# A change to a kernel

A Trainium2 kernel in raw Bass. Each change is traced through the code before it is run; then its result is given, and at the end why.

## The inputs

From the reference program:

~~~python
D_MODEL = 1024
BATCH = 1
SEQ = 1024
DEPTH = 1
CHUNK = 64
Q_BLOCK = 128
MIX_WIDTH = D_MODEL
MLA_HEADS = 4
QK_NOPE_DIM = 128
QK_ROPE_DIM = 64
V_HEAD_DIM = 128
Q_LORA_RANK = 256
KV_LORA_RANK = 128
MLA_WIDTH = MLA_HEADS * V_HEAD_DIM
POOL_WIDTH = MIX_WIDTH - MLA_WIDTH
POOL_WINDOWS = (2, 4, 8, 16)
POOL_GROUPS = len(POOL_WINDOWS)
POOL_GROUP_DIM = POOL_WIDTH // POOL_GROUPS
IN_COLS = Q_LORA_RANK + KV_LORA_RANK + QK_ROPE_DIM + POOL_WIDTH
D_FF = ((8 * D_MODEL + 3 * 256 - 1) // (3 * 256)) * 256
ROPE_THETA = 10000.0
EPS = 1e-6
SM_SCALE = (QK_NOPE_DIM + QK_ROPE_DIM) ** -0.5
N_MOD = 6
kernel_name = "hybrid_mla_pool_adaln_block"
_drawn_inputs = setup_inputs
def setup_inputs(seed: int = 0) -> dict:
    key = jax.random.key(seed)
    ks = jax.random.split(key, 24)
    f32 = jnp.float32
    nrm = lambda k, shape, s: jax.random.normal(k, shape, f32) * s
    gain = lambda k, shape: 1.0 + 0.05 * jax.random.normal(k, shape, f32)
    x = jax.random.normal(ks[0], (BATCH, SEQ, D_MODEL), f32)
    c = jax.random.normal(ks[1], (BATCH, D_MODEL), f32)
    offset = jax.random.randint(ks[2], (BATCH, 1), 0, 8192, dtype=jnp.int32)
    positions = offset + jnp.arange(SEQ, dtype=jnp.int32)[None, :]
    return {
        "x": x,
        "c": c,
        "positions": positions,
        "w_ada": nrm(ks[3], (DEPTH, D_MODEL, N_MOD * D_MODEL), 0.5 * D_MODEL ** -0.5),
        "b_ada": nrm(ks[4], (DEPTH, N_MOD * D_MODEL), 0.02),
        "g_mix": gain(ks[5], (DEPTH, D_MODEL)),
        "w_in": nrm(ks[6], (DEPTH, D_MODEL, IN_COLS), D_MODEL ** -0.5),
        "g_q": gain(ks[7], (DEPTH, Q_LORA_RANK)),
        "g_kv": gain(ks[8], (DEPTH, KV_LORA_RANK)),
        "w_uq": nrm(ks[9], (DEPTH, Q_LORA_RANK, MLA_HEADS, QK_NOPE_DIM + QK_ROPE_DIM), Q_LORA_RANK ** -0.5),
        "w_uk": nrm(ks[10], (DEPTH, KV_LORA_RANK, MLA_HEADS, QK_NOPE_DIM), KV_LORA_RANK ** -0.5),
        "w_uv": nrm(ks[11], (DEPTH, KV_LORA_RANK, MLA_HEADS, V_HEAD_DIM), KV_LORA_RANK ** -0.5),
        "w_pool": nrm(ks[12], (DEPTH, POOL_GROUPS, POOL_GROUP_DIM, POOL_GROUP_DIM), POOL_GROUP_DIM ** -0.5),
        "pool_scale": gain(ks[13], (DEPTH, POOL_WIDTH)),
        "w_o": nrm(ks[14], (DEPTH, MIX_WIDTH, D_MODEL), MIX_WIDTH ** -0.5),
        "g_ffn": gain(ks[15], (DEPTH, D_MODEL)),
        "w_gate": nrm(ks[16], (DEPTH, D_MODEL, D_FF), D_MODEL ** -0.5),
        "w_up": nrm(ks[17], (DEPTH, D_MODEL, D_FF), D_MODEL ** -0.5),
        "w_down": nrm(ks[18], (DEPTH, D_FF, D_MODEL), D_FF ** -0.5),
        "g_final": gain(ks[19], (D_MODEL,)),
    }
def setup_inputs(seed=0):
    import zlib
    import numpy as np
    out = dict(_drawn_inputs(seed))
    spreads = {}
    factors = {'g_mix': 5.294,
     'g_q': 8.0,
     'g_kv': 8.0,
     'w_uk': 2.846,
     'pool_scale': 5.703,
     'g_ffn': 3.862}
    for name, (base, spread) in spreads.items():
        noise = np.random.default_rng([zlib.crc32(name.encode()), seed]).standard_normal(out[name].shape)
        drawn = base * np.exp(spread * noise) if base else spread * noise
        out[name] = __import__('jax').numpy.asarray(drawn.astype(out[name].dtype))
    for name, factor in factors.items():
        out[name] = (out[name] * factor).astype(out[name].dtype)
    return out
~~~

## The kernel

This version passes the check below. Parts that the changes do not touch are left out, as marked.

~~~python
from contextlib import ExitStack
import numpy as np
import concourse.bass as bass
from concourse import mybir
ALU = mybir.AluOpType
ACT = mybir.ActivationFunctionType
AX = mybir.AxisListType
F32 = mybir.dt.float32
F32R = mybir.dt.float32r
BF16 = mybir.dt.bfloat16
I32 = mybir.dt.int32
P = 128
SEQ = 1024
D = 1024
KT = D // P
NT = SEQ // P
HALF = 512
HEADS = 4
NOPE = 128
ROPE = 64
RH = ROPE // 2
QR = 256
LAT = 128
VD = 128
TM = QR + LAT + ROPE
TMW = TM + ROPE
CHUNK = 64
GROUPS = 4
PADW = 16
DFF = 2816
FT = DFF // P
NC = FT // 2
EPS = 1e-6
SCALE = float((NOPE + ROPE) ** -0.5)
MASKED = -float(2.0 ** 100)
HI, LO = 0, 1
PASSES = ((HI, LO), (HI, HI), (LO, HI))
RSQRT_MAGIC = float(0x5F3759DF)
ROUND_MAGIC = float(3 * 2 ** 22)
N_ROWS = 48 + 8 + 8 + 4
ROW_MIX, ROW_FFN, ROW_POOL = 48, 56, 64
KB = 1024
def two_pi_parts():
    rest, parts = 2 * np.pi, []
    for _ in range(4):
        e = int(np.floor(np.log2(rest))) - 6
        part = float(np.floor(rest / 2.0 ** e) * 2.0 ** e)
        parts.append(part)
        rest -= part
    return parts + [float(np.float32(rest))]
def hybrid_block(nc, x, c, positions, w_ada, b_ada, g_mix, w_in, g_q, g_kv, w_uq, w_uk, w_uv,
# ... lines 52 to 55 left out
    nc.alloc_sbuf_tensor("arena", [P, (229344 - base) // 4], F32)
    def at(name, kb, shape, dt=F32):
        return nc.alloc_sbuf_tensor_at(name, shape, dt, offset=base + int(kb * KB))
    def sem(name):
        return enter(nc.semaphore(name))
    X = at("X", 0, [P, NT, D])
    PT = at("PT", 0, [P, 2, NT, HEADS, P], F32R)
    U = at("U", 0, [P, GROUPS, PADW + SEQ])
    UR = at("UR", 0, [P, GROUPS, PADW + SEQ], F32R)
    WIN = at("WIN", 16.25, [P, 2, PADW + SEQ])
    ropeK = at("ropeK", 16.25, [P, 2, NT, 2, RH])
    ropeQ = at("ropeQ", 16.25, [P, 2, HEADS, 2, RH])
    QRD = at("QRD", 18.25, [P, 2, HEADS, 2, ROPE])
    WP = at("WP", 24.5, [P, 2, GROUPS, P], F32R)
    WPraw = at("WPraw", 26.5, [P, GROUPS, P])
    HT = at("HT", 32, [P, 2, KT, SEQ], F32R)
    HTf = at("HTf", 64, [P, KT, SEQ])
    ADA0 = at("ADA0", 32, [P, 4, 4, HALF])
    QRAW = at("QRAW", 32, [P, NT, HEADS, ROPE])
    QN = at("QN", 40, [P, 2, 2, HALF], F32R)
    POOLHI = at("POOLHI", 64, [P, GROUPS, SEQ], F32R)
    QS = at("QS", 64, [P, HEADS, SEQ], F32R)
    WTM = at("WTM", 96, [P, 2, KT, TM], F32R)
    WTMraw = at("WTMraw", 110, [P, KT, TM])
    LT = at("LT", 96, [P, 3, 2, SEQ], F32R)
    PR = at("PR", 96, [P, HEADS, SEQ])
    WUV = at("WUV", 120, [P, 2, HEADS, VD], F32R)
    WUVraw = at("WUVraw", 122, [P, HEADS, VD])
    WU = at("WU", 124, [P, 2, 2, KT, P], F32R)
    WUraw = at("WUraw", 124, [P, 2, 2, KT, P])
    ADAS = at("ADAS", 124, [P, 4, 4, HALF])
# ... lines 87 to 89 left out
    WUQ = at("WUQ", 140, [P, 2, 2, HEADS, NOPE + ROPE], F32R)
    WUQraw = at("WUQraw", 146, [P, 2, HEADS, NOPE + ROPE])
    WUK = at("WUK", 152, [P, 2, HEADS, LAT], F32R)
    WUKraw = at("WUKraw", 152, [P, HEADS, NOPE])
    TMO = at("TMO", 156, [P, NT, TMW])
    JUNK = at("JUNK", 188, [P, SEQ])
    ACC = at("ACC", 172, [P, 2, HALF])
    OL = at("OL", 172, [P, 2, HALF], F32R)
    CKV = at("CKV", 176, [P, 2, NT, LAT], F32R)
    KRT = at("KRT", 184, [P, 2, SEQ], F32R)
    COS = at("COS", 192, [P, NT, RH])
    SIN = at("SIN", 193, [P, NT, RH])
    GQ = at("GQ", 194, [P, QR])
    GKV = at("GKV", 195, [P, LAT])
    ROWS = at("ROWS", 195.5, [P, P])
    ANG = at("ANG", 176, [P, NT, RH])
    TURN = at("TURN", 177, [P, NT, RH])
    SHALF = at("SHALF", 178, [P, NT, RH])
    SQUART = at("SQUART", 179, [P, NT, RH])
    SHROW = at("SHROW", 180, [P, 2, HALF])
# ... lines 110 to 120 left out
    MIX = [at("MIX0", 164, [P, HALF]), at("MIX1", 168, [P, HALF])]
    JUNK2 = at("JUNK2", 180, [P, SEQ])
    XN = at("XN", 184, [P, 2, D])
    ADA2 = at("ADA2", 180, [P, 2, 4, HALF])
    ACTS = at("ACTS", 96, [P, 4, 2, SEQ], F32R)
    WGU = at("WGU", 128, [P, 2, 2, 2, KT, P], F32R)
    WGUraw = at("WGUraw", 128, [P, 2, 2, 2, KT, P])
    WD = at("WD", 160, [P, 2, 2, D], F32R)
    WDraw = at("WDraw", 168, [P, 2, D])
    WD2 = at("WD2", 128, [P, 2, 2, D], F32R)
    WD2raw = at("WD2raw", 136, [P, 2, D])
    HID = at("HID", 176, [P, 2, HALF])
    IDENT = at("IDENT", 196, [P, P])
    ONES = at("ONES", 196.5, [P, P])
    MASKQ = at("MASKQ", 197, [P, P], BF16)
    MASKK = at("MASKK", 197.25, [P, P], BF16)
    o = 197.5
    def small(name, n, dt=F32):
        nonlocal o
        t = at(name, o, [P, n], dt)
        o += (4 * n + 31) // 32 * 32 / KB
        return t
    COLS = small("COLS", N_ROWS)
    MOD = small("MOD", 32)
    G1 = small("G1", KT)
    G2 = small("G2", KT)
    CT = small("CT", KT)
    CS = small("CS", KT)
    POSI = small("POSI", NT, I32)
    POSF = small("POSF", NT)
    FREQ = small("FREQ", RH)
    INV = small("INV", 16)
    SS = small("SS", 16)
    VAR = small("VAR", 16)
    RS = small("RS", 16)
    RT = small("RT", 16)
    RI = small("RI", 16, I32)
    VHALF = small("VHALF", 1)
    NEGM = small("NEGM", 32)
    SUM = small("SUM", 32)
    RSUM = small("RSUM", 32)
# ... lines 162 to 164 left out
    RS3 = small("RS3", NT)
    assert o <= 199.8
    GT1 = at("GT1", 199.8125, [P, D])
    GT2 = at("GT2", 203.8125, [P, D])
    PS = enter(nc.psum_tensor("PS", [P, 8, HALF], F32))
    names = """c_in rows_in pos_in freq_in gq_in gkv_in gt_in wp_in wuv_in wuq_in wuk_in gfin_in out_done
# ... lines 171 to 173 left out
        wu_hi wu_ready u_done u_out windowed pooled lt_T lt_hi lt_lo pool_hi pool_lo wp_hi wp_ready pm_done pm_y pm_hi pm_lo
        wuq_hi wuq_ready wukT wuk_hi wuk_ready wuv_hi wuv_ready
        qr_done qr_raw qr_rot qr_dup qr_T qr_hi qr_lo qn_done qn_hi qn_lo ql_done ql_hi ql_lo
        s_done negmax exp_done rsum p_norm p_T pt_hi pt_lo pv_done ol_hi ol_lo op_done y_hi y_lo
        wo_hi wo_ready mix_done mix_gated x_new ss2 rs2 xn2 t2 ev2 h2_hi h2_ready
        wgu_hi wgu_ready wd_fold wd_hi wd_ready gu_half silu hid act_hi act_ready
        d_bank d_free ss3 rs3 fin""".split()
    S = {n: sem(n) for n in names}
    x_in = [sem(f"x_in{t}") for t in range(NT)]
    sc1_in = [sem(f"sc1_in{i}") for i in range(4)]
    sh1_in = [sem(f"sh1_in{i}") for i in range(4)]
    ada_in = [sem(f"ada_in{i}") for i in range(2)]
    wtm_in = [sem(f"wtm_in{i}") for i in range(4)]
# ... lines 187 to 191 left out
    out_d = out.rearrange("b (t p) d -> (b t) p d", p=P)
# ... lines 193 to 199 left out
    DVE_CHUNKS = (2, 3, 4, 5, 6, 7, 8, 9, 10, 11)
    N_PIECES = 2 * len(DVE_CHUNKS)
    def ada_piece(j):
        if j < 4:
            return ADA0[:, j], sc1_in[j], 16
        ring = ADA1 if j < 8 else ADA2
        return ring[:, j % 2], ada_in[j % 2], 16 * ((j - 4) // 2 + 1)
    def ada_source(ch, kh):
        return ada_d[:, 4 * kh:4 * kh + 4, ch * HALF:(ch + 1) * HALF]
    def flat(ap):
        return ap.rearrange("p a b -> p (a b)")
    def tok(t):
        return slice(t * P, (t + 1) * P)
    def half(i):
        return slice(i * HALF, (i + 1) * HALF)
    BLOCKS = list(range(NT - 1, -1, -1))
    UNITS = [(n_, h, j0) for n_ in range(NT) for h in range(HEADS) for j0 in range(0, BLOCKS[n_] + 1, 4)]
    def units(n_, h):
        return [(q, j0, min(4, BLOCKS[n_] + 1 - j0)) for q, (a, b, j0) in enumerate(UNITS) if (a, b) == (n_, h)]
    def units_done(n_, h):
        return units(n_, h)[-1][0] + 1
    GORDER = list(range(GROUPS - 1, -1, -1))
# ... lines 222 to 224 left out
    def _(sp):
        def load_ada(j):
            buf, s, _ = ada_piece(j)
            if j == 4:
                sp.wait_ge(S["sh1_rows"], 1)
            elif j == 16:
                sp.wait_ge(S["t2"], NT)
            if j >= 4:
                sp.wait_ge(S["acc_done"], j - 1)
            sp.dma_start(buf, ada_source(DVE_CHUNKS[j // 2], j % 2)).then_inc(s, 16)
        sp.dma_start(CT[:], c.rearrange("b (p t) -> p (b t)", t=KT)).then_inc(S["c_in"], 16)
        def load_sh1(j):
            sp.dma_start(ADAS[:, j], ada_source(j // 2, j % 2)).then_inc(sh1_in[j], 16)
        def load_x(t):
            sp.dma_start(X[:, t, :], x_d[t]).then_inc(x_in[t], 16)
# ... lines 240 to 259 left out
        sp.wait_ge(S["gt_zero"], 1)
        sp.dma_start(GT1[0:1, :], b_ada[:, 2 * D:3 * D]).then_inc(S["gt_in"], 16)
        sp.dma_start(GT2[0:1, :], b_ada[:, 5 * D:6 * D]).then_inc(S["gt_in"], 16)
        def load_wu(i):
            g = GORDER[i]
            sp.dma_start(WUraw[:, i % 2, LO], win_d[:, :, TM + g * P:TM + (g + 1) * P]).then_inc(wu_in[i % 2], 16)
# ... lines 266 to 270 left out
        sp.wait_ge(S["t1"], NT)
        sp.dma_start(WPraw[:], w_pool.rearrange("l g c d -> c (l g) d")).then_inc(S["wp_in"], 16)
        load_ada(6)
        load_ada(7)
        sp.wait_ge(S["tm_done"], NT)
        sp.dma_start(WUVraw[:], w_uv.rearrange("l c h v -> c (l h) v")).then_inc(S["wuv_in"], 16)
        sp.wait_ge(S["acc_done"], 8)
        sp.dma_start(WUQraw[:], wuq_d).then_inc(S["wuq_in"], 16)
        sp.dma_start(WUKraw[:], w_uk.rearrange("l c h d -> c (l h) d")).then_inc(S["wuk_in"], 16)
        for i in (2, 3):
            sp.wait_ge(S["u_done"], 2 * (i - 1))
            load_wu(i)
        sp.wait_ge(S["ql_done"], 8)
        for i in range(4):
            sp.dma_start(WO0raw[:, 2 * i:2 * i + 2, :], wo_d[:, 2 * i:2 * i + 2, half(0)]).then_inc(wo_in[i], 16)
        for n_, tiles in ((4, (7, 6, 3, 2)), (NT, (5, 4))):
            sp.wait_ge(S["pv_done"], n_)
            for t in tiles:
# ... lines 289 to 298 left out
        def load_wgu(f, s):
            sp.dma_start(WGUraw[:, s, LO, 0], gate_d[:, :, bass.ds(f * P, P)]).then_inc(wgu_in[s], 16)
            sp.dma_start(WGUraw[:, s, LO, 1], up_d[:, :, bass.ds(f * P, P)]).then_inc(wgu_in[s], 16)
        def load_wd(i, buf=WDraw):
            sp.dma_start(buf[:], down_d[:, bass.ds(2 * i, 2), :]).then_inc(wd_in, 16)
# ... lines 304 to 307 left out
        load_wd(0)
        sp.dma_start(GT1[:], g_final.partition_broadcast(P)).then_inc(S["gfin_in"], 16)
        def chunk_loads(i):
            for s in range(2):
                sp.wait_ge(S["gu_half"], 4 * i + s + 3)
                load_wgu(2 * i + 2 + s, s)
            if not isinstance(i, int) or i > 0:
                sp.wait_ge(S["d_bank"], 16 * i)
                load_wd(i)
        for j in range(16, N_PIECES):
# ... lines 318 to 322 left out
        chunk_loads(NC - 2)
        sp.wait_ge(S["gu_half"], 4 * (NC - 1) + 3)
        sp.wait_ge(S["wd_fold"], NC - 1)
        load_wd(NC - 1, WD2raw)
        for t in range(NT):
            sp.wait_ge(S["fin"], t + 1)
            sp.dma_start(out_d[t], X[:, t, :]).then_inc(S["out_done"], 16)
        sp.wait_ge(S["out_done"], 16 * NT)
    @block.gpsimd
    def _(pool):
        n = 0
        def then(ins):
            nonlocal n
            n += 1
            ins.then_inc(S["pool_step"], 1)
            pool.wait_ge(S["pool_step"], n)
# ... lines 339 to 357 left out
        def wu_hi(g):
            pool.wait_ge(wu_in[g % 2], 16 * (g // 2 + 1))
            pool.tensor_scalar(flat(WU[:, g % 2, HI]), flat(WUraw[:, g % 2, LO]), 1.0, 0.0, ALU.mult, ALU.add).then_inc(S["wu_hi"], 1)
# ... lines 361 to 370 left out
        both = TMO[:, :, QR + LAT:TMW].rearrange("p t (c a d) -> p t c a d", c=2, a=2)
        def twice(ap):
            return ap.rearrange("p t (o d) -> p t o d", o=1).broadcast_to([P, NT, 2, RH])
# ... lines 374 to 423 left out
        def x_add(m, c_, t):
            pool.wait_ge(S["mix_gated"], m + 1)
            if c_ == 0:
                pool.wait_ge(x_in[t], 32)
            pool.tensor_tensor(X[:, t, half(c_)], X[:, t, half(c_)], MIX[m % 2][:], ALU.add).then_inc(S["x_new"], 1)
        for m, t in enumerate(BLOCKS):
            x_add(m, 0, t)
        def h2_hi(t):
            pool.wait_ge(S["ev2"], t + 1)
            pool.tensor_scalar(HT[:, HI, :, tok(t)], HTf[:, :, tok(t)], 1.0, 0.0, ALU.mult, ALU.add).then_inc(S["h2_hi"], 1)
        def wd_fold(i, buf=WDraw):
            pool.wait_ge(wd_in, 16 * i + 16)
            for r in range(2):
                ins = pool.tensor_tensor(buf[:, r], buf[:, r], GT2[:], ALU.mult)
            ins.then_inc(S["wd_fold"], 1)
# ... lines 439 to 444 left out
        pool.wait_ge(S["gt_ready"], 4)
        wd_fold(0)
        wd_fold(1)
        with pool.Fori(2, NC - 1) as i:
            wd_fold(i)
        wd_fold(NC - 1, WD2raw)
    @block.scalar
    def _(act):
        act.wait_ge(S["c_in"], 16)
        act.activation(CS[:], CT[:], ACT.Silu).then_inc(S["act_silu"], 1)
        act.wait_ge(S["ang_ready"], 1)
        act.activation(SHALF[:], ANG[:], ACT.Sin, scale=0.5)
        act.activation(SQUART[:], ANG[:], ACT.Sin, scale=0.25).then_inc(S["sin_ready"], 1)
        def squares1(t):
            act.wait_ge(x_in[t], 16)
            act.activation(JUNK[:], X[:, t, :], ACT.Square, accum_out=SS[:, t:t + 1]).then_inc(S["ss1"], 1)
            act.wait_ge(S["ss1"], t + 1)
        def modulate1(t):
            act.wait_ge(S["t1"], t + 1)
            act.wait_ge(S["modcols"], 1)
            for k in range(KT):
                last = act.activation(HTf[:, k, tok(t)], PS[:, 2 * (t % 2) + k // 4, (k % 4) * P:(k % 4 + 1) * P],
                                      ACT.Identity, scale=G1[:, k:k + 1], bias=MOD[:, k:k + 1])
            last.then_inc(S["hmod"], 1)
        def tm_out(t):
            act.wait_ge(S["tm_done"], t + 1)
            b = 4 + t % 2
            act.activation(TMO[:, t, 0:TM], PS[:, b, 0:TM], ACT.Copy)
            act.activation(JUNK2[:, 0:QR], PS[:, b, 0:QR], ACT.Square, accum_out=SS[:, t:t + 1])
            act.activation(JUNK2[:, QR:QR + LAT], PS[:, b, QR:QR + LAT], ACT.Square,
                           accum_out=SS[:, 8 + t:9 + t]).then_inc(S["tm_out"], 1)
            act.wait_ge(S["tm_out"], t + 1)
        squares1(0)
        act.wait_ge(S["sh1_rows"], 1)
        act.activation(SHROW[0:1], PS[0:1, 4:6, :], ACT.Copy).then_inc(S["sh1_out"], 1)
        for t in range(1, 4):
            squares1(t)
# ... lines 482 to 489 left out
        def u_out(i):
            g = GORDER[i]
            for hf in range(2):
                act.wait_ge(S["u_done"], 2 * i + hf + 1)
                act.activation(U[:, g, PADW + hf * HALF:PADW + (hf + 1) * HALF], PS[:, hf, :], ACT.Copy).then_inc(S["u_out"], 1)
        def lt_hi(t):
            act.wait_ge(S["lt_T"], t + 1)
            b = 2 + t % 2
            act.activation(LT[:, :, HI, tok(t)], PS[:, b, 0:3 * P].rearrange("p (k n) -> p k n", k=3), ACT.Copy)
            act.activation(KRT[:, HI, tok(t)], PS[:, b, 3 * P:], ACT.Copy).then_inc(S["lt_hi"], 1)
        def pooled_hi(i):
            g = GORDER[i]
            act.wait_ge(S["pooled"], i + 1)
            act.wait_ge(S["u_done"], 2 * GROUPS)
            act.activation(POOLHI[:, g], U[:, g, PADW:], ACT.Copy).then_inc(S["pool_hi"], 1)
        u_out(0)
        u_out(1)
# ... lines 507 to 519 left out
        def pm_y(m):
            g, hf = GORDER[m // 2], m % 2
            act.wait_ge(S["pm_done"], m + 1)
            act.activation(HTf[:, 4 + g, half(hf)], PS[:, m % 2, :], ACT.Copy,
                           scale=COLS[:, ROW_POOL + g:ROW_POOL + g + 1]).then_inc(S["pm_y"], 1)
        def ql_hi(i):
            hf, h = 1 - i // 4, i % 4
            act.wait_ge(S["ql_done"], i + 1)
            act.activation(QLhi[:, h, half(hf)], PS[:, 6 + i % 2, :], ACT.Copy).then_inc(S["ql_hi"], 1)
        def qr_twice(i):
            act.wait_ge(S["qr_rot"], i + 1)
            act.activation(QRD[:, i % 2, :, 1], QRD[:, i % 2, :, 0], ACT.Copy).then_inc(S["qr_dup"], 1)
# ... lines 532 to 535 left out
        for i, t in enumerate(BLOCKS):
# ... lines 537 to 543 left out
            act.wait_ge(S["pm_y"], 8)
            act.activation(HT[:, HI, 4 + g, half(hf)], HTf[:, 4 + g, half(hf)], ACT.Copy).then_inc(S["pm_hi"], 1)
            act.wait_ge(S["qr_T"], i + 1)
            act.activation(QS[:, :, tok(t)], PS[:, 2 + i % 2, :].rearrange("p (h n) -> p h n", h=HEADS), ACT.Copy).then_inc(S["qr_hi"], 1)
            if i < NT - 2:
                qr_twice(i + 2)
        ql_hi(7)
        def softmax_exp(n_, b, h):
            m = 4 * n_ + h
            act.wait_ge(S["negmax"], m + 1)
            if n_ >= 1:
                act.wait_ge(S["p_T"], units_done(n_ - 1, h))
            sl = 2 * (h % 2)
            act.activation(PR[:, h, 0:(b + 1) * P], flat(PS[:, sl:sl + 2, :])[:, 0:(b + 1) * P], ACT.Exp,
                           scale=SCALE, bias=NEGM[:, m:m + 1], accum_out=SUM[:, m:m + 1]).then_inc(S["exp_done"], 1)
        def normalise(m):
            if m < 0:
                return
            h, b = m % 4, BLOCKS[m // 4]
            act.wait_ge(S["rsum"], m + 1)
            act.activation(PR[:, h, 0:(b + 1) * P], PR[:, h, 0:(b + 1) * P], ACT.Copy, scale=RSUM[:, m:m + 1]).then_inc(S["p_norm"], 1)
        def turned_hi(n_, h):
            for q, j0, nj in units(n_, h):
                act.wait_ge(S["p_T"], q + 1)
                if h == 0 and n_ >= 1:
                    act.wait_ge(S["pv_done"], n_)
                act.activation(PT[:, HI, j0:j0 + nj, h, :],
                               PS[:, 4 + q % 2, 0:nj * P].rearrange("p (j n) -> p j n", j=nj), ACT.Copy).then_inc(S["pt_hi"], 1)
        def latent_hi(n_):
            act.wait_ge(S["pv_done"], n_ + 1)
            if n_ >= 1:
                act.wait_ge(S["op_done"], n_)
            act.activation(OL[:, HI], PS[:, 6, :], ACT.Copy).then_inc(S["ol_hi"], 1)
        def out_hi(n_):
            act.wait_ge(S["op_done"], n_ + 1)
            act.activation(HT[:, HI, 0:HEADS, tok(BLOCKS[n_])], PS[:, 7, :].rearrange("p (h n) -> p h n", h=HEADS),
                           ACT.Copy).then_inc(S["y_hi"], 1)
        for n_ in range(NT):
            for h in range(HEADS + 1):
# ... lines 583 to 598 left out
        for k in WO1_ORDER:
            act.wait_ge(wo_in[k % 4], 48)
            act.activation(WOhi[1][k], WOraw[1][k], ACT.Copy).then_inc(S["wo_hi"], 1)
        def squares2(t):
            act.wait_ge(S["x_new"], NT + t + 1)
            if t == 0:
                act.wait_ge(S["acc_done"], 16)
            act.activation(JUNK2[:], X[:, t, :], ACT.Square, accum_out=SS2[:, t:t + 1]).then_inc(S["ss2"], 1)
            act.wait_ge(S["ss2"], t + 1)
        def modulate2(t):
            act.wait_ge(S["t2"], t + 1)
            act.wait_ge(S["modcols"], 2)
            for k in range(KT):
                bank = 4 + 2 * (t % 2) + k // 4
                last = act.activation(HTf[:, k, tok(t)], PS[:, bank, (k % 4) * P:(k % 4 + 1) * P], ACT.Identity,
                                      scale=G2[:, k:k + 1], bias=MOD[:, 16 + k:17 + k])
            last.then_inc(S["ev2"], 1)
        def wgu_hi(i, s):
            act.wait_ge(wgu_in[s], 32 * i + 32)
            act.activation(WGU[:, s, HI].rearrange("p a k n -> p (a k n)"),
                           WGUraw[:, s, LO].rearrange("p a k n -> p (a k n)"), ACT.Copy).then_inc(S["wgu_hi"], 1)
        def wd_hi(i, rows=WD, raw=WDraw):
            act.wait_ge(S["wd_fold"], i + 1)
            act.activation(flat(rows[:, HI]), flat(raw[:]), ACT.Copy).then_inc(S["wd_hi"], 1)
        for t in range(NT):
            squares2(t)
# ... lines 625 to 630 left out
        def chunk_act(i, par, more=True):
            first = isinstance(i, int) and i == 0
            if not first:
                wgu_hi(i, 1)
            for hf in range(2):
                for s in range(2):
                    m = 4 * i + 2 * hf + s
                    act.wait_ge(S["gu_half"], m + 1)
                    if not isinstance(m, int) or m >= 2:
                        act.wait_ge(S["act_ready"], m - 1)
                    act.activation(HID[:, s], PS[:, 2 * s, :], ACT.Silu).then_inc(S["silu"], 1)
                    act.wait_ge(S["hid"], m + 1)
                    act.activation(ACTS[:, 2 * par + s, HI, half(hf)], HID[:, s], ACT.Copy).then_inc(S["act_hi"], 1)
                    if hf == 1 and s == 0:
                        if not first:
                            wd_hi(i - 1)
            if more:
                wgu_hi(i + 1, 0)
        chunk_act(0, 0)
        with act.Fori(0, (NC - 3) // 2) as j:
            for par in (1, 0):
                chunk_act(2 * j + (1 if par else 2), par)
        chunk_act(NC - 2, (NC - 2) % 2)
        chunk_act(NC - 1, (NC - 1) % 2, more=False)
        wd_hi(NC - 1, WD2, WD2raw)
        for t in range(NT):
            act.wait_ge(S["d_free"], 4 + 16 * (NC - 1) + 2 * t + 2)
            act.activation(JUNK2[:], X[:, t, :], ACT.Square, accum_out=SS3[:, t:t + 1]).then_inc(S["ss3"], 1)
            act.wait_ge(S["ss3"], t + 1)
    @block.vector
    def _(dve):
        n = 0
        def then(ins):
            nonlocal n
            n += 1
            ins.then_inc(S["dve_step"], 1)
            dve.wait_ge(S["dve_step"], n)
        def inverse_root(res, ss, cols, width, done):
            v, r, rt, ri = VAR[:, 0:cols], RS[:, 0:cols], RT[:, 0:cols], RI[:, 0:cols]
            if res is not None:
                r = res
            then(dve.tensor_scalar(v, ss, 1.0 / width, EPS, ALU.mult, ALU.add))
            if cols == 1:
                dve.tensor_scalar(VHALF[:], v, -0.5, None, ALU.mult)
            then(dve.tensor_scalar(ri, v.bitcast(I32), 1, None, ALU.logical_shift_right))
            then(dve.tensor_scalar(r.bitcast(I32), ri, -1.0, RSQRT_MAGIC, ALU.mult, ALU.add))
            for step in range(3):
                if cols == 1:
                    then(dve.tensor_scalar(rt, r, r, VHALF[:], ALU.mult, ALU.mult))
                else:
                    then(dve.tensor_tensor(rt, r, r, ALU.mult))
                    then(dve.scalar_tensor_tensor(rt, rt, -0.5, v, ALU.mult, ALU.mult))
                ins = dve.scalar_tensor_tensor(r, rt, 1.5, r, ALU.add, ALU.mult)
                if step < 2:
                    then(ins)
            ins.then_inc(done, 1)
        def accumulate(j):
            buf, s, v = ada_piece(j)
            o_, kh = divmod(j, 2)
            ch = DVE_CHUNKS[o_]
            dve.wait_ge(s, v)
            gate_sum = ch in (4, 5, 10, 11)
            if gate_sum:
                dve.wait_ge(S["gt_in"], 32)
                acc = (GT1 if ch < 6 else GT2)[:, half(ch % 2)]
            else:
                acc = ACC[:, ch % 2]
                if kh == 0 and o_ >= 2:
                    dve.wait_ge(S["colsum"], o_ - 1)
            for t in range(4):
                cs = CS[:, 4 * kh + t:4 * kh + t + 1]
                if not gate_sum and kh == 0 and t == 0:
                    ins = dve.tensor_scalar(acc, buf[:, t, :], cs, None, ALU.mult)
                else:
                    ins = dve.scalar_tensor_tensor(acc, buf[:, t, :], cs, acc, ALU.mult, ALU.add)
                if t < 3:
                    then(ins)
            ins.then_inc(S["acc_done"], 1)
            dve.wait_ge(S["acc_done"], j + 1)
        def xn1(t):
            dve.tensor_scalar(X[:, t, :], X[:, t, :], RS[:, t:t + 1], None, ALU.mult).then_inc(S["xn1"], 1)
        def lo(out_, full, hi, ready):
            dve.tensor_tensor(out_, full, hi.bitcast(F32), ALU.subtract).then_inc(ready, 1)
# ... lines 714 to 732 left out
        def roots1(t0):
            dve.wait_ge(S["ss1"], t0 + 2)
            inverse_root(RS[:, t0:t0 + 2], SS[:, t0:t0 + 2], 2, D, S["rs1"])
            dve.wait_ge(S["rs1"], t0 // 2 + 1)
            xn1(t0)
            xn1(t0 + 1)
        def h_lo(t):
            dve.wait_ge(S["h_hi"], t + 1)
            lo(HT[:, LO, :, tok(t)], HTf[:, :, tok(t)], HT[:, HI, :, tok(t)], S["h_ready"])
# ... lines 742 to 745 left out
        dve.scalar_tensor_tensor(G1[:], MOD[:, 8:16], 1.0, COLS[:, ROW_MIX:ROW_MIX + 8], ALU.add, ALU.mult).then_inc(S["modcols"], 1)
# ... lines 747 to 751 left out
        for t0 in range(0, NT, 2):
# ... lines 753 to 756 left out
        def wu_lo(g):
            dve.wait_ge(S["wu_hi"], g + 1)
            lo(flat(WU[:, g % 2, LO]), flat(WUraw[:, g % 2, LO]), flat(WU[:, g % 2, HI]), S["wu_ready"])
        def gate(n_):
            dve.wait_ge(S["colsum"], (3, 4, 9, 10)[n_])
            gt = GT1 if n_ < 2 else GT2
            dve.tensor_copy(gt[:, half(n_ % 2)], PS[:, 6 + n_ % 2 if n_ < 2 else 4 + n_ % 2, :]).then_inc(S["gt_ready"], 1)
# ... lines 764 to 790 left out
        def lt_lo(t):
            dve.wait_ge(S["lt_hi"], t + 1)
            b = 2 + t % 2
            dve.tensor_tensor(LT[:, :, LO, tok(t)], PS[:, b, 0:3 * P].rearrange("p (k n) -> p k n", k=3),
                              LT[:, :, HI, tok(t)].bitcast(F32), ALU.subtract)
            lo(KRT[:, LO, tok(t)], PS[:, b, 3 * P:], KRT[:, HI, tok(t)], S["lt_lo"])
        def pooled(i):
            g = GORDER[i]
            dve.wait_ge(S["windowed"], i + 1)
            sums = WIN[:, (0, 1, 0, 1)[g], PADW:]
            dve.scalar_tensor_tensor(U[:, g, PADW:], sums, 1.0 / 2 ** (g + 1), U[:, g, PADW:],
                                     ALU.mult, ALU.subtract).then_inc(S["pooled"], 1)
# ... lines 803 to 826 left out
        def pm_lo(m):
            g, hf = GORDER[m // 2], m % 2
            dve.wait_ge(S["pm_hi"], m + 1)
            lo(HT[:, LO, 4 + g, half(hf)], HTf[:, 4 + g, half(hf)], HT[:, HI, 4 + g, half(hf)], S["pm_lo"])
        def ql_lo(i):
            hf, h = 1 - i // 4, i % 4
            dve.wait_ge(S["ql_hi"], i + 1)
            lo(QLlo[:, h, half(hf)], PS[:, 6 + i % 2, :], QLhi[:, h, half(hf)], S["ql_lo"])
# ... lines 835 to 844 left out
        def row_max(n_, h):
            m = 4 * n_ + h
            dve.wait_ge(S["s_done"], m + 1)
            sl = 2 * (h % 2)
            then(dve.tensor_reduce(NEGM[:, m:m + 1], flat(PS[:, sl:sl + 2, :])[:, 0:(BLOCKS[n_] + 1) * P], AX.X, ALU.max))
            dve.tensor_scalar(NEGM[:, m:m + 1], NEGM[:, m:m + 1], -SCALE, None, ALU.mult).then_inc(S["negmax"], 1)
        def inv_sum(m):
            if m < 0:
                return
            dve.wait_ge(S["exp_done"], m + 1)
            dve.reciprocal(RSUM[:, m:m + 1], SUM[:, m:m + 1]).then_inc(S["rsum"], 1)
        def turned_lo(n_, h):
            for q, j0, nj in units(n_, h):
                dve.wait_ge(S["pt_hi"], q + 1)
                dve.tensor_tensor(PT[:, LO, j0:j0 + nj, h, :],
                                  PS[:, 4 + q % 2, 0:nj * P].rearrange("p (j n) -> p j n", j=nj),
                                  PT[:, HI, j0:j0 + nj, h, :].bitcast(F32), ALU.subtract).then_inc(S["pt_lo"], 1)
        def latent_lo(n_):
            dve.wait_ge(S["ol_hi"], n_ + 1)
            lo(OL[:, LO], PS[:, 6, :], OL[:, HI], S["ol_lo"])
        def out_lo(n_):
            dve.wait_ge(S["y_hi"], n_ + 1)
            t = tok(BLOCKS[n_])
            lo(HT[:, LO, 0:HEADS, t], PS[:, 7, :].rearrange("p (h n) -> p h n", h=HEADS), HT[:, HI, 0:HEADS, t], S["y_lo"])
        for n_ in range(NT):
# ... lines 870 to 884 left out
        def wo_lo(j):
            k = WO1_ORDER[j]
            dve.wait_ge(S["wo_hi"], KT + j + 1)
            lo(WOlo[1][k], WOraw[1][k], WOhi[1][k], S["wo_ready"])
        def gated(m, c_):
            dve.wait_ge(S["mix_done"], m + 1)
            if m >= 2:
                dve.wait_ge(S["x_new"], m - 1)
            dve.tensor_tensor(MIX[m % 2][:], PS[:, m % 4, :], GT1[:, half(c_)], ALU.mult).then_inc(S["mix_gated"], 1)
        for m in range(NT):
            gated(m, 0)
# ... lines 896 to 900 left out
            if m >= 2:
                accumulate(6 + m)
        def wgu_lo(i, s):
            dve.wait_ge(S["wgu_hi"], 2 * i + s + 1)
            dve.tensor_tensor(WGU[:, s, LO].rearrange("p a k n -> p (a k n)"),
                              WGUraw[:, s, LO].rearrange("p a k n -> p (a k n)"),
                              WGU[:, s, HI].bitcast(F32).rearrange("p a k n -> p (a k n)"), ALU.subtract).then_inc(S["wgu_ready"], 1)
        def h2_lo(t):
            dve.wait_ge(S["h2_hi"], t + 1)
            lo(HT[:, LO, :, tok(t)], HTf[:, :, tok(t)], HT[:, HI, :, tok(t)], S["h2_ready"])
        def xn2(t):
            dve.wait_ge(S["ss2"], t + 1)
            inverse_root(RS2[:, t:t + 1], SS2[:, t:t + 1], 1, D, S["rs2"])
            dve.wait_ge(S["rs2"], t + 1)
            if t >= 2:
                dve.wait_ge(S["t2"], t - 1)
            dve.tensor_scalar(XN[:, t % 2], X[:, t, :], RS2[:, t:t + 1], None, ALU.mult).then_inc(S["xn2"], 1)
        for t in range(NT):
            gated(NT + t, 1)
            if t < 2:
                accumulate(14 + t)
            if t == 2:
                dve.wait_ge(S["colsum"], 8)
                then(dve.tensor_tensor(MOD[:, 16:32], PS[:, 7, 16:32], COLS[:, 24:40], ALU.add))
                dve.scalar_tensor_tensor(G2[:], MOD[:, 24:32], 1.0, COLS[:, ROW_FFN:ROW_FFN + 8],
                                         ALU.add, ALU.mult).then_inc(S["modcols"], 1)
            if t >= 1:
                xn2(t - 1)
            if t >= 3:
                h2_lo(t - 3)
            if t == 6:
                wgu_lo(0, 0)
        xn2(NT - 1)
        h2_lo(NT - 3)
        wgu_lo(0, 1)
        h2_lo(NT - 2)
        h2_lo(NT - 1)
        def hid(m, r):
            dve.wait_ge(S["silu"], m + 1)
            dve.tensor_tensor(HID[:, r], HID[:, r], PS[:, 2 * r + 1, :], ALU.mult).then_inc(S["hid"], 1)
        def act_lo(m, r, slot, hf):
            dve.wait_ge(S["act_hi"], m + 1)
            lo(ACTS[:, slot, LO, half(hf)], HID[:, r], ACTS[:, slot, HI, half(hf)], S["act_ready"])
        def wd_lo(i, rows=WD, raw=WDraw):
            dve.wait_ge(S["wd_hi"], i + 1)
            lo(flat(rows[:, LO]), flat(raw[:]), flat(rows[:, HI]), S["wd_ready"])
        def add_down(i, wgu_next=False):
            for m in range(2 * NT):
                if m == 3 and wgu_next:
                    wgu_lo(i + 2, 0)
                t, c_ = divmod(m, 2)
                dve.wait_ge(S["d_bank"], 16 * i + m + 1)
                dve.tensor_tensor(X[:, t, half(c_)], PS[:, 4 + m % 4, :], X[:, t, half(c_)], ALU.add).then_inc(S["d_free"], 1)
        def chunk_dve(i, par, more=True):
            first = isinstance(i, int) and i == 0
            if not first:
                wgu_lo(i, 1)
            for hf in range(2):
                for s in range(2):
                    m = 4 * i + 2 * hf + s
                    hid(m, s)
                    act_lo(m, s, 2 * par + s, hf)
                    if hf == 1 and s == 0 and not first:
                        wd_lo(i - 1)
                    if first and m < 2:
                        accumulate(16 + 2 * m)
                        accumulate(17 + 2 * m)
            if first:
                wgu_lo(i + 1, 0)
            else:
                add_down(i - 1, wgu_next=more)
        chunk_dve(0, 0)
        gate(2)
        gate(3)
        dve.sem_inc(S["d_free"], 4)
        with dve.Fori(0, (NC - 3) // 2) as j:
            for par in (1, 0):
                chunk_dve(2 * j + (1 if par else 2), par)
        chunk_dve(NC - 2, (NC - 2) % 2)
        chunk_dve(NC - 1, (NC - 1) % 2, more=False)
        wd_lo(NC - 1, WD2, WD2raw)
        def finish(t0, n_):
            dve.wait_ge(S["ss3"], t0 + n_)
            inverse_root(RS3[:, t0:t0 + n_], SS3[:, t0:t0 + n_], n_, D, S["rs3"])
            dve.wait_ge(S["gfin_in"], 16)
            for t in range(t0, t0 + n_):
                if t == t0:
                    dve.wait_ge(S["rs3"], {0: 1, 2: 2, 4: 3, 6: 4, 7: 5}[t])
                dve.scalar_tensor_tensor(X[:, t, :], X[:, t, :], RS3[:, t:t + 1], GT1[:], ALU.mult, ALU.mult).then_inc(S["fin"], 1)
        for m in range(2 * NT):
            t, c_ = divmod(m, 2)
            dve.wait_ge(S["d_bank"], 16 * (NC - 1) + m + 1)
            dve.tensor_tensor(X[:, t, half(c_)], PS[:, 4 + m % 4, :], X[:, t, half(c_)], ALU.add).then_inc(S["d_free"], 1)
            if m in (5, 9, 13):
                finish((m - 5) // 2, 2)
        finish(6, 1)
        finish(7, 1)
    @block.tensor
    def _(pe):
        def product(ps, terms):
            terms = list(terms)
            for n_, (l, r) in enumerate(terms):
                ins = pe.matmul(ps, l, r, start=(n_ == 0), stop=(n_ == len(terms) - 1))
            return ins
        pe.wait_ge(S["pool_const"], 1)
        def col_sum(o_):
            ch = DVE_CHUNKS[o_]
            pe.wait_ge(S["acc_done"], 2 * o_ + 2)
            if ch in (4, 5, 10, 11):
                gt, bank = (GT1, 6 + ch % 2) if ch < 6 else (GT2, 4 + ch % 2)
                if ch == 4:
                    pe.wait_ge(S["modcols"], 1)
                pe.matmul(PS[:, bank, :], ONES[:], gt[:, half(ch % 2)], start=True, stop=True).then_inc(S["colsum"], 1)
                return
            col = 4 * ch if ch < 4 else 16 + 4 * (ch - 6)
            for j in range(4):
                ins = pe.matmul(PS[:, 7, col + j:col + j + 1], ACC[:, ch % 2, j * P:(j + 1) * P], ONES[:, 0:1], start=True, stop=True)
            ins.then_inc(S["colsum"], 1)
# ... lines 1019 to 1033 left out
        def turn_x1(t):
            pe.wait_ge(S["xn1"], t + 1)
            if t >= 2:
                pe.wait_ge(S["hmod"], t - 1)
            for k in range(KT):
                ins = pe.transpose(PS[:, 2 * (t % 2) + k // 4, (k % 4) * P:(k % 4 + 1) * P], X[:, t, k * P:(k + 1) * P], IDENT[:])
            ins.then_inc(S["t1"], 1)
# ... lines 1041 to 1051 left out
        def pool_group(i):
            pe.wait_ge(S["wu_ready"], i + 1)
            for hf in range(2):
                if i >= 1:
                    pe.wait_ge(S["u_out"], 2 * i - 1 + hf)
                product(PS[:, hf, :], [(WU[:, i % 2, a, k, :], HT[:, b, k, half(hf)]) for k in range(KT) for a, b in PASSES]
                        ).then_inc(S["u_done"], 1)
        def turn_latents(t):
            pe.wait_ge(S["tm_norm"], NT)
            pe.wait_ge(S["kr_ready"], 1)
            if t >= 2:
                pe.wait_ge(S["lt_lo"], t - 1)
            for i, c0 in enumerate((0, P, QR, QR + LAT)):
                ins = pe.transpose(PS[:, 2 + t % 2, i * P:(i + 1) * P], TMO[:, t, c0:c0 + P], IDENT[:])
            ins.then_inc(S["lt_T"], 1)
# ... lines 1067 to 1097 left out
        def q_nope(i):
            hf, h = 1 - i // 4, i % 4
            if i == 0:
                pe.wait_ge(S["wuk_ready"], 1)
            if i >= 2:
                pe.wait_ge(S["qn_lo"], i - 1)
            product(PS[:, 4 + i % 2, :], [(WUQ[:, a, k, h, 0:NOPE], LT[:, k, b, half(hf)]) for k in range(2) for a, b in PASSES]
                    ).then_inc(S["qn_done"], 1)
        def q_latent(i):
            h = i % 4
            if i == 0:
                pe.wait_ge(S["gt_ready"], 2)
            pe.wait_ge(S["qn_lo"], i + 1)
            if i >= 2:
                pe.wait_ge(S["ql_lo"], i - 1)
            product(PS[:, 6 + i % 2, :], [(WUK[:, a, h, :], QN[:, i % 2, b, :]) for a, b in PASSES]).then_inc(S["ql_done"], 1)
        def turn_rope(i):
            pe.wait_ge(S["qr_dup"], i + 1)
            pe.wait_ge(S["qr_raw"], NT)
            if i >= 2:
                pe.wait_ge(S["qr_lo"], i - 1)
            for h in range(HEADS):
                ins = pe.transpose(PS[:, 2 + i % 2, h * P:(h + 1) * P], QRD[:, i % 2, h].rearrange("p a d -> p (a d)"), IDENT[:])
            ins.then_inc(S["qr_T"], 1)
# ... lines 1122 to 1127 left out
        QL = (QLhi, QLlo)
# ... lines 1129 to 1150 left out
        def turn_p(n_, h):
            pe.wait_ge(S["p_norm"], 4 * n_ + h + 1)
            for q, j0, nj in units(n_, h):
                if q >= 2:
                    pe.wait_ge(S["pt_lo"], q - 1)
                for j in range(nj):
                    ins = pe.transpose(PS[:, 4 + q % 2, j * P:(j + 1) * P], PR[:, h, (j0 + j) * P:(j0 + j + 1) * P], IDENT[:])
                ins.then_inc(S["p_T"], 1)
        def values(n_):
            b = BLOCKS[n_]
            pe.wait_ge(S["ckv_ready"], 1)
            pe.wait_ge(S["pt_lo"], units_done(n_, HEADS - 1))
            if n_ >= 1:
                pe.wait_ge(S["ol_lo"], n_)
            product(PS[:, 6, :], [(CKV[:, a_, j, :], PT[:, b_, j].rearrange("p h n -> p (h n)"))
                                  for j in range(b + 1) for a_, b_ in PASSES]).then_inc(S["pv_done"], 1)
        def up_values(n_):
            pe.wait_ge(S["wuv_ready"], 1)
            pe.wait_ge(S["ol_lo"], n_ + 1)
            if n_ >= 1:
                pe.wait_ge(S["y_lo"], n_)
            for h in range(HEADS):
                ins = product(PS[:, 7, h * P:(h + 1) * P], [(WUV[:, a_, h, :], OL[:, b_, h * P:(h + 1) * P]) for a_, b_ in PASSES])
            ins.then_inc(S["op_done"], 1)
        for n_ in range(NT):
# ... lines 1176 to 1185 left out
        def mix(m):
# ... lines 1187 to 1194 left out
                pe.wait_ge(S["mix_gated"], m - 3)
            W = {HI: WOhi[c_], LO: WOlo[c_]}
            product(PS[:, m % 4, :], [(HT[:, a_, k, tok(t)], W[b_][k]) for k in range(KT) for a_, b_ in PASSES]
                    ).then_inc(S["mix_done"], 1)
        def turn_x(t):
            pe.wait_ge(S["xn2"], t + 1)
            if t >= 2:
                pe.wait_ge(S["ev2"], t - 1)
            for k in range(KT):
                ins = pe.transpose(PS[:, 4 + 2 * (t % 2) + k // 4, (k % 4) * P:(k % 4 + 1) * P], XN[:, t % 2, k * P:(k + 1) * P], IDENT[:])
            ins.then_inc(S["t2"], 1)
        mix(0)
        up_values(NT - 2)
# ... lines 1208 to 1210 left out
        for m in range(2, 2 * NT):
            mix(m)
            if m in (5, 7, 8, 10):
                col_sum({5: 4, 7: 5, 8: 6, 10: 7}[m])
            if m >= NT + 2:
                turn_x(m - NT - 2)
        turn_x(NT - 2)
        def gate_up(i, s, hf, first=False):
            if hf == 0:
                pe.wait_ge(S["wgu_ready"], 2 * i + s + 1)
            m = 4 * i + 2 * hf + s
            if not first:
                pe.wait_ge(S["hid"], m - 1)
            for a in range(2):
                ins = product(PS[:, 2 * s + a, :], [(WGU[:, s, w_, a, k, :], HT[:, h_, k, half(hf)])
                                                    for k in range(KT) for w_, h_ in PASSES])
            ins.then_inc(S["gu_half"], 1)
        def down(i, par, rows=WD):
            pe.wait_ge(S["wd_ready"], i + 1)
            pe.wait_ge(S["act_ready"], 4 * i + 4)
            for m in range(2 * NT):
                t, c_ = divmod(m, 2)
                pe.wait_ge(S["d_free"], 16 * i + m + 1)
                product(PS[:, 4 + m % 4, :], [(ACTS[:, 2 * par + s, a_, tok(t)], rows[:, b_, s, half(c_)])
                                              for s in range(2) for a_, b_ in PASSES]).then_inc(S["d_bank"], 1)
        pe.wait_ge(S["h2_ready"], 4)
        for s in range(2):
            pe.wait_ge(S["mix_gated"], 2 * NT - 2 + 2 * s)
            gate_up(0, s, 0, first=True)
            if s == 0:
                turn_x(NT - 1)
        pe.wait_ge(S["h2_ready"], NT)
        for s in range(2):
            gate_up(0, s, 1)
        col_sum(8)
        col_sum(9)
        def chunk_pe(i, par):
            for hf in range(2):
                for s in range(2):
                    gate_up(i, s, hf)
            down(i - 1, 1 - par)
# ... lines 1252 to 1258 left out
_INS = ["x", "c", "positions", "w_ada", "b_ada", "g_mix", "w_in", "g_q", "g_kv", "w_uq", "w_uk", "w_uv",
        "w_pool", "pool_scale", "w_o", "g_ffn", "w_gate", "w_up", "w_down", "g_final"]
def kernel(**inputs):
# ... lines 1262 to 1265 left out
    for name in _INS:
        a = np.ascontiguousarray(inputs[name])
        arrays[f"in_{name}"] = a
        args.append(nc.dram_tensor(f"in_{name}", a.shape, mybir.dt.from_np(a.dtype), kind="ExternalInput").ap())
    f = np.power(10000.0, -np.arange(RH) / RH).astype(np.float32)
    arrays["freqs"] = f
    args.append(nc.dram_tensor("freqs", f.shape, F32, kind="ExternalInput").ap())
    args.append(nc.dram_tensor("out", (1, SEQ, D), F32, kind="ExternalOutput").ap())
# ... lines 1274 to 1277 left out
~~~

## The check

Each version is built for the chip and then run in the instruction-level simulator with its race detector on. The run must end, and the outputs must be finite and agree with the reference within bounds. A version can fail by a data race, a semaphore race, a deadlock, NaN or inf, wrong values, a read of memory that it has not written, or a refusal by the build. The simulator fills memory that was never written with NaN and refuses most reads of bytes that still belong to an earlier tile.

## Change 1, to the kernel above

~~~diff
--- before.py
+++ after.py
@@ -129,6 +129,7 @@
     WDraw = at("WDraw", 168, [P, 2, D])
     WD2 = at("WD2", 128, [P, 2, 2, D], F32R)
     WD2raw = at("WD2raw", 136, [P, 2, D])
+    XG = at("XG", 32, [P, NT, D])
     HID = at("HID", 176, [P, 2, HALF])
     IDENT = at("IDENT", 196, [P, P])
     ONES = at("ONES", 196.5, [P, P])
@@ -177,7 +178,7 @@
         s_done negmax exp_done rsum p_norm p_T pt_hi pt_lo pv_done ol_hi ol_lo op_done y_hi y_lo
         wo_hi wo_ready mix_done mix_gated x_new ss2 rs2 xn2 t2 ev2 h2_hi h2_ready
         wgu_hi wgu_ready wd_fold wd_hi wd_ready gu_half silu hid act_hi act_ready
-        d_bank d_free ss3 rs3 fin""".split()
+        d_bank d_free ss3 rs3 x_gain fin""".split()
     S = {n: sem(n) for n in names}
     x_in = [sem(f"x_in{t}") for t in range(NT)]
     sc1_in = [sem(f"sc1_in{i}") for i in range(4)]
@@ -274,12 +275,13 @@
         load_ada(7)
         sp.wait_ge(S["tm_done"], NT)
         sp.dma_start(WUVraw[:], w_uv.rearrange("l c h v -> c (l h) v")).then_inc(S["wuv_in"], 16)
+        sp.wait_ge(S["u_done"], 2)
+        load_wu(2)
         sp.wait_ge(S["acc_done"], 8)
         sp.dma_start(WUQraw[:], wuq_d).then_inc(S["wuq_in"], 16)
         sp.dma_start(WUKraw[:], w_uk.rearrange("l c h d -> c (l h) d")).then_inc(S["wuk_in"], 16)
-        for i in (2, 3):
-            sp.wait_ge(S["u_done"], 2 * (i - 1))
-            load_wu(i)
+        sp.wait_ge(S["u_done"], 4)
+        load_wu(3)
         sp.wait_ge(S["ql_done"], 8)
         for i in range(4):
             sp.dma_start(WO0raw[:, 2 * i:2 * i + 2, :], wo_d[:, 2 * i:2 * i + 2, half(0)]).then_inc(wo_in[i], 16)
@@ -326,7 +328,7 @@
         load_wd(NC - 1, WD2raw)
         for t in range(NT):
             sp.wait_ge(S["fin"], t + 1)
-            sp.dma_start(out_d[t], X[:, t, :]).then_inc(S["out_done"], 16)
+            sp.dma_start(out_d[t], XG[:, t, :]).then_inc(S["out_done"], 16)
         sp.wait_ge(S["out_done"], 16 * NT)
     @block.gpsimd
     def _(pool):
@@ -448,6 +450,11 @@
         with pool.Fori(2, NC - 1) as i:
             wd_fold(i)
         wd_fold(NC - 1, WD2raw)
+        pool.wait_ge(S["gfin_in"], 16)
+        pool.wait_ge(S["gu_half"], 4 * NC)
+        for t in range(NT):
+            pool.wait_ge(S["d_free"], 4 + 16 * (NC - 1) + 2 * t + 2)
+            pool.tensor_tensor(XG[:, t, :], X[:, t, :], GT1[:], ALU.mult).then_inc(S["x_gain"], 1)
     @block.scalar
     def _(act):
         act.wait_ge(S["c_in"], 16)
@@ -602,7 +609,7 @@
         def squares2(t):
             act.wait_ge(S["x_new"], NT + t + 1)
             if t == 0:
-                act.wait_ge(S["acc_done"], 16)
+                act.wait_ge(S["acc_done"], 15)
             act.activation(JUNK2[:], X[:, t, :], ACT.Square, accum_out=SS2[:, t:t + 1]).then_inc(S["ss2"], 1)
             act.wait_ge(S["ss2"], t + 1)
         def modulate2(t):
@@ -642,9 +649,11 @@
                     act.wait_ge(S["hid"], m + 1)
                     act.activation(ACTS[:, 2 * par + s, HI, half(hf)], HID[:, s], ACT.Copy).then_inc(S["act_hi"], 1)
                     if hf == 1 and s == 0:
-                        if not first:
+                        if first:
+                            wgu_hi(i + 1, 0)
+                        else:
                             wd_hi(i - 1)
-            if more:
+            if more and not first:
                 wgu_hi(i + 1, 0)
         chunk_act(0, 0)
         with act.Fori(0, (NC - 3) // 2) as j:
@@ -653,10 +662,18 @@
         chunk_act(NC - 2, (NC - 2) % 2)
         chunk_act(NC - 1, (NC - 1) % 2, more=False)
         wd_hi(NC - 1, WD2, WD2raw)
+        def scale_out(t):
+            act.wait_ge(S["rs3"], (1, 1, 1, 1, 2, 2, 3, 4)[t])
+            act.wait_ge(S["x_gain"], t + 1)
+            act.activation(XG[:, t, :], XG[:, t, :], ACT.Copy, scale=RS3[:, t:t + 1]).then_inc(S["fin"], 1)
         for t in range(NT):
             act.wait_ge(S["d_free"], 4 + 16 * (NC - 1) + 2 * t + 2)
             act.activation(JUNK2[:], X[:, t, :], ACT.Square, accum_out=SS3[:, t:t + 1]).then_inc(S["ss3"], 1)
             act.wait_ge(S["ss3"], t + 1)
+            if t >= 4:
+                scale_out(t - 4)
+        for t in range(NT - 4, NT):
+            scale_out(t)
     @block.vector
     def _(dve):
         n = 0
@@ -917,6 +934,8 @@
             dve.tensor_scalar(XN[:, t % 2], X[:, t, :], RS2[:, t:t + 1], None, ALU.mult).then_inc(S["xn2"], 1)
         for t in range(NT):
             gated(NT + t, 1)
+            if t >= 1:
+                xn2(t - 1)
             if t < 2:
                 accumulate(14 + t)
             if t == 2:
@@ -924,8 +943,6 @@
                 then(dve.tensor_tensor(MOD[:, 16:32], PS[:, 7, 16:32], COLS[:, 24:40], ALU.add))
                 dve.scalar_tensor_tensor(G2[:], MOD[:, 24:32], 1.0, COLS[:, ROW_FFN:ROW_FFN + 8],
                                          ALU.add, ALU.mult).then_inc(S["modcols"], 1)
-            if t >= 1:
-                xn2(t - 1)
             if t >= 3:
                 h2_lo(t - 3)
             if t == 6:
@@ -948,6 +965,8 @@
             for m in range(2 * NT):
                 if m == 3 and wgu_next:
                     wgu_lo(i + 2, 0)
+                if m == 10 and not wgu_next:
+                    wd_lo(NC - 1, WD2, WD2raw)
                 t, c_ = divmod(m, 2)
                 dve.wait_ge(S["d_bank"], 16 * i + m + 1)
                 dve.tensor_tensor(X[:, t, half(c_)], PS[:, 4 + m % 4, :], X[:, t, half(c_)], ALU.add).then_inc(S["d_free"], 1)
@@ -960,14 +979,15 @@
                     m = 4 * i + 2 * hf + s
                     hid(m, s)
                     act_lo(m, s, 2 * par + s, hf)
-                    if hf == 1 and s == 0 and not first:
-                        wd_lo(i - 1)
+                    if hf == 1 and s == 0:
+                        if first:
+                            wgu_lo(i + 1, 0)
+                        else:
+                            wd_lo(i - 1)
                     if first and m < 2:
                         accumulate(16 + 2 * m)
                         accumulate(17 + 2 * m)
-            if first:
-                wgu_lo(i + 1, 0)
-            else:
+            if not first:
                 add_down(i - 1, wgu_next=more)
         chunk_dve(0, 0)
         gate(2)
@@ -978,23 +998,20 @@
                 chunk_dve(2 * j + (1 if par else 2), par)
         chunk_dve(NC - 2, (NC - 2) % 2)
         chunk_dve(NC - 1, (NC - 1) % 2, more=False)
-        wd_lo(NC - 1, WD2, WD2raw)
-        def finish(t0, n_):
+        def roots3(t0, n_):
             dve.wait_ge(S["ss3"], t0 + n_)
             inverse_root(RS3[:, t0:t0 + n_], SS3[:, t0:t0 + n_], n_, D, S["rs3"])
-            dve.wait_ge(S["gfin_in"], 16)
-            for t in range(t0, t0 + n_):
-                if t == t0:
-                    dve.wait_ge(S["rs3"], {0: 1, 2: 2, 4: 3, 6: 4, 7: 5}[t])
-                dve.scalar_tensor_tensor(X[:, t, :], X[:, t, :], RS3[:, t:t + 1], GT1[:], ALU.mult, ALU.mult).then_inc(S["fin"], 1)
         for m in range(2 * NT):
             t, c_ = divmod(m, 2)
             dve.wait_ge(S["d_bank"], 16 * (NC - 1) + m + 1)
             dve.tensor_tensor(X[:, t, half(c_)], PS[:, 4 + m % 4, :], X[:, t, half(c_)], ALU.add).then_inc(S["d_free"], 1)
-            if m in (5, 9, 13):
-                finish((m - 5) // 2, 2)
-        finish(6, 1)
-        finish(7, 1)
+            if m == 9:
+                roots3(0, 4)
+            elif m == 13:
+                roots3(4, 2)
+            elif m == 14:
+                roots3(6, 1)
+        roots3(7, 1)
     @block.tensor
     def _(pe):
         def product(ps, terms):
@@ -1214,7 +1231,6 @@
                 col_sum({5: 4, 7: 5, 8: 6, 10: 7}[m])
             if m >= NT + 2:
                 turn_x(m - NT - 2)
-        turn_x(NT - 2)
         def gate_up(i, s, hf, first=False):
             if hf == 0:
                 pe.wait_ge(S["wgu_ready"], 2 * i + s + 1)
@@ -1238,6 +1254,7 @@
             pe.wait_ge(S["mix_gated"], 2 * NT - 2 + 2 * s)
             gate_up(0, s, 0, first=True)
             if s == 0:
+                turn_x(NT - 2)
                 turn_x(NT - 1)
         pe.wait_ge(S["h2_ready"], NT)
         for s in range(2):
~~~

### Trace

1. Hunks in order.
 - `XG` at 32 KB, [P, 8, 1024] F32, 32 KB, bytes 32 to 64 KB. New semaphore `x_gain`.
 - SP: `load_wu(2)` goes ahead of the `acc_done` 8 wait and the WUQ/WUK loads. The output DMA now reads `XG`.
 - Pool: a final loop `XG = X * GT1`, behind `gfin_in`, `gu_half` 44 and `d_free`.
 - ACT: the `squares2(0)` wait falls from 16 to 15. `wgu_hi(1, 0)` moves inside chunk 0. `scale_out` is added.
 - DVE: `xn2(t - 1)` moves ahead of `accumulate(14 + t)` and ahead of the `t == 2` MOD block. `wgu_lo(1, 0)` comes earlier. `wd_lo(NC - 1)` moves into the last `add_down`. `finish` becomes `roots3`.
 - PE: `turn_x(6)` moves behind `gate_up(0, 0, 0)`.

2. Does XG overwrite live HT? HT HI occupies 32 to 64 KB. Its last reader is `gate_up(10, 1, 1)`, m = 43, which raises `gu_half` to 44. Pool holds `pool.wait_ge(S["gu_half"], 4 * NC)` = 44. ACTS starts at 96 KB. Closed by that wait.

3. Is `load_wu(2)` safe earlier? It writes WU slot 0 LO, bytes 128 to 132 KB, the same bytes as `load_wu(0)`. `sp.wait_ge(S["u_done"], 2)` covers both halves of `pool_group(0)`, the last reader. WUQraw and WUKraw still wait for `acc_done` 8. Whether anything ahead of `pool_group(0)` needs WUQ sits in omitted lines and is not guessed.

4. Is acc_done 15 enough for JUNK2? ADA2 is two 8 KB slots: slot 0 at 180 to 188, slot 1 at 188 to 196. JUNK2 is 180 to 184, inside slot 0, last read by `accumulate(14)`, which raises `acc_done` to 15. `accumulate(15)` reads slot 1 only. Closed.

5. XN at the moved `xn2`: XN[0] is 184 to 188, XN[1] is 188 to 192. At t = 1, `xn2(0)` writes 184 to 188 after `accumulate(14)` has been awaited, while piece 15 sits at 188 and above. At t = 2, `xn2(1)` writes 188 to 192, after `accumulate(15)` and its own `dve.wait_ge(S["acc_done"], j + 1)`. SBUF is sound.

6. What else did the old position of `xn2` order? At t = 2 the old sequence was `gated(10)`, wait `colsum` 8, `then(dve.tensor_tensor(MOD[:, 16:32], PS[:, 7, 16:32], ...))`, and only afterwards `xn2(1)`, which raises `xn2` to 2. The new sequence is `gated(10)`, `xn2(1)`, then the `colsum` wait and the read of PS bank 7. Who else touches bank 7 here?

7. PE side. `turn_x(t)` writes `PS[:, 4 + 2 * (t % 2) + k // 4, (k % 4) * P:...]`.
 - t = 0: banks 4 and 5.
 - t = 1: banks 6 and 7. With k = 4 it writes PS[:, 7, 0:128], over columns 16:32.

 Its waits are `pe.wait_ge(S["xn2"], t + 1)` = 2 and, only for t >= 2, `ev2`. So for t = 1 the sole printed guard is `xn2` >= 2.

8. Run the order. PE: `mix(10)`, `col_sum(7)` (colsum reaches 8), `turn_x(0)`, `mix(11)`, `turn_x(1)`. `mix(11)` reuses bank 3 behind `mix_gated` 8, which precedes `gated(10)` on DVE. `mix` is partly left out, yet its printed wait does not reach the MOD read. On DVE, `xn2(1)` signals, and the MOD read is issued afterwards. Its completion is carried by `dve_step` and later `modcols` 2, and `turn_x` waits on neither. The first later ordering is `turn_x(2)`, through `ev2` 1, since `modulate2(0)` waits `modcols` 2; that is after `turn_x(1)`.

9. Could `colsum` close it? It orders PE's sums before the DVE read, the opposite direction. PE's queue order places `turn_x(1)` after `col_sum(7)`, but nothing places it after the DVE read. Before the change the `then` around that read, ahead of the `xn2` increment, supplied the edge. Now PE's write and DVE's read of the same bytes in bank 7 are unordered. The Trainium skill's PSUM page says that accesses by two engines to one bank and quadrant must be semaphore-guarded and that the chip does not arbitrate them.

10. Remaining places. `turn_x(6)` later: `gate_up(0, 0, 0)` uses banks 0 and 1 (`mix_gated` 14) and tokens 0 to 511 (`h2_ready` 4). DVE reaches `wgu_lo(0, 0)` at t = 6 and needs only tiles up to 3 before it. Its old `xn2(6)` also followed `wgu_lo(0, 0)`, so `wgu_hi(0, 0)` must precede `modulate2(6)` on ACT. No cycle follows.

11. Chunk 0: `wgu_hi(1, 0)` waits `wgu_in[0]` 64, whose load waits `gu_half` 3, the last read of slot 0 by m = 2. ADA pieces 16 to 19 are consumed by m = 1 on DVE, so SP is not held by them.

12. `wd_lo(10)` at m = 10 of `add_down(9)`: it needs `wd_hi` 11, fold 11 and the WD2raw load behind `gu_half` 43 and ten folds. None needs the rest of that `add_down`; the d_bank 144 for `load_wd(9)` is already past. WD2 lies in WGU slot 0, finished at 43. Closed.

13. Tail: `roots3` raises `rs3` to 1, 2, 3, 4 for tiles 0-3, 4-5, 6, 7, matching `(1, 1, 1, 1, 2, 2, 3, 4)[t]`. At m = 9, `ss3` 4 needs only `d_free` up to tile 3; ACT reaches `scale_out(0)` after `squares` of tile 4, whose adds are already issued. The scratch RT read by the final step is followed by several awaited `then` steps before RT is rewritten. `scale_out` waits `x_gain`, SP waits `fin`. The value remains X * rs * g.

14. Weighing: the tail, the weight moves and the SBUF reuse all hold. The order between `xn2(1)` and the read of `PS[:, 7, 16:32]` does not, and it is missing on every schedule. Should PE win, MOD would also be wrong, but the race detector is expected to report the unordered pair in bank 7 first.

Verdict before the run: it fails with a data race (chance of passing: 5 in 100).

### Result

The version failed with a data race.

~~~text
PsumBankConflict: PSUM bank conflict (core 0): PE WRITE(PS) and the earlier DVE READ(PS) both use PSUM bank 7, partitions 0-31, and nothing orders them: the earlier instruction is DVE instruction #472 and engine PE is only synchronized with DVE instructions through #471.
Prior Instruction I-2633 : DVE TensorTensor wait:S[colsum]>=8 out=[dt.float32@MOD_138_set+16:[[32, 128], [1, 16]]] in=[dt.float32@PS_set+3600:[[4096, 128], [1, 16]], dt.float32@COLS_137_set+24:[[68, 128], [1, 16]]] op=AluOpType.add  update:S[dve_step]++1
Current Instruction I-5293 :  PE Matmult out=[dt.float32@PS_set+3584:[[4096, 128], [1, 128]]] in=[dt.float32@IDENT_133_set:[[128, 128], [1, 128]], dt.float32@XN_122_set+1536:[[2048, 128], [1, 128]]] start_tensor_calc=True stop_tensor_calc=True is_transpose=True tile_size=(128, 128) tile_position=(0, 0) 
~~~

## Trying a fix

Steps 6 to 9 found this fault. DVE instruction #472 (I-2633) is the MOD read of `PS` bank 7, columns 16:32; I-5293 is the bank 7 transpose at `k` = 4 in `turn_x(1)`. PE knows DVE only through #471. The `t == 2` block must again complete before `xn2(1)` signals.

~~~diff
--- before.py
+++ after.py
@@ -935,8 +935,4 @@
         for t in range(NT):
             gated(NT + t, 1)
-            if t >= 1:
-                xn2(t - 1)
-            if t < 2:
-                accumulate(14 + t)
             if t == 2:
                 dve.wait_ge(S["colsum"], 8)
@@ -944,4 +940,8 @@
                 dve.scalar_tensor_tensor(G2[:], MOD[:, 24:32], 1.0, COLS[:, ROW_FFN:ROW_FFN + 8],
                                          ALU.add, ALU.mult).then_inc(S["modcols"], 1)
+            if t >= 1:
+                xn2(t - 1)
+            if t < 2:
+                accumulate(14 + t)
             if t >= 3:
                 h2_lo(t - 3)
~~~

The awaited MOD read now precedes the `xn2` increment to 2 on which `turn_x(1)` waits. `xn2(0)` still runs ahead of `accumulate(15)`. No cycle arises: `col_sum(7)` needs `acc_done` 16, complete at `t` = 1, and precedes `turn_x(1)` on PE. The main remaining risk is a second fault in the later part that the stopped run may not have reached: chunk 0, `wd_lo` in the last `add_down`, or the XG tail. Their printed counts recount soundly. Chance of passing: 87 in 100.

The patched version passed the check.

The pass bears out the forecast for the whole checked run; the patched version was not run on a chip. The patch cures the fault. It gives up the earlier place of `xn2(1)` but keeps `xn2(0)` ahead of `accumulate(15)`. A `modcols` 2 wait in `turn_x(1)` could keep both; that was not tried. "The `t == 2` block must again complete" asks too much: the MOD read must, while the `G2` instruction does not touch bank 7.

## Why change 1 failed

The deciding rule is that two engines may not touch one PSUM bank and quadrant unordered. It stands in the Trainium skill's PSUM page and in the message. In the version before the change, the `dve_step` wait inside `then` held back the signal of `xn2(1)` until the read was complete.

On a chip. The same page reports `PSUM_COLLISION` and wrong data for overlapping accesses on trn2, so the run can end with that error and wrong values when the two overlap. That overlap was not run.

The trace in hindsight. The verdict before the run was right, by the right cause; steps 6 to 9 decided it.

Step 10 is false where DVE before `wgu_lo(0, 0)` "needs only tiles up to 3 before it". In the same trip, `xn2(5)` waits for `ss2` 6 and `t2` 4, so squares up to tile 5 are needed; tile 3 is the bound for `h2_lo` alone. Its finding of no cycle still stands, as the patched version keeps that placement and passes.

Step 8 names the wrong edge as the first later ordering. `turn_x(2)` waits for `xn2` 3 before it waits for `ev2` 1, and `xn2(2)` at t = 3 follows the awaited MOD read, so `xn2` 3 is the first edge. It still comes after `turn_x(1)`, so the finding is unchanged.

Steps 3 and 8 touched partly left-out code and said so. The pass settles for the checker the question that step 3 left open about `load_wu(2)`, and it agrees with the trace on XG and the tail; the patched version leaves all three as the change made them.

To carry over. When a signalling instruction is moved ahead of a PSUM read or write on the same engine, check whether that signal was the only edge holding back another engine's next access to that bank and quadrant, including early trips where a ring wait such as `t >= 2` is not yet active.
